# A change to a kernel

A Trainium2 kernel in Tile. Each change is traced through the code before it is run; then its result is given, and at the end why.

## The inputs

From the reference program:

~~~python
D_MODEL = 2048
BATCH = 1
SEQ = 256
DEPTH = 1
EPS = 1e-6
D_MIX = 2 * D_MODEL
CONV_WIDTH = 4
LRU_WIDTH = D_MIX // 2
LRU_HEADS = 16
LRU_HEAD_DIM = LRU_WIDTH // LRU_HEADS
LRU_C = 8.0
SSD_WIDTH = D_MIX - LRU_WIDTH
SSD_HEAD_DIM = 64
SSD_HEADS = SSD_WIDTH // SSD_HEAD_DIM
SSD_GROUPS = 4
HEADS_PER_GROUP = SSD_HEADS // SSD_GROUPS
SSD_STATE = 128
SSD_CHUNK = 128
SSD_GN = SSD_GROUPS * SSD_STATE
XBC_WIDTH = SSD_WIDTH + 2 * SSD_GN
O_LRU_GATE = 0
O_LRU_X = O_LRU_GATE + LRU_WIDTH
O_SSD_Z = O_LRU_X + LRU_WIDTH
O_SSD_XBC = O_SSD_Z + SSD_WIDTH
O_SSD_DT = O_SSD_XBC + XBC_WIDTH
IN_WIDTH = O_SSD_DT + SSD_HEADS
PEER_HEADS = 8
PEER_KEYS = 128
PEER_EXPERTS = PEER_KEYS * PEER_KEYS
PEER_TOPK = 16
PEER_QDIM = 256
PEER_HALF = PEER_QDIM // 2
PEER_BLOCK = 128
kernel_name = "hybrid_rglru_ssd_peer_adaln"
~~~

The reference program's inputs, by name, type and shape:

~~~text
x: float32 [1, 256, 2048]
c: float32 [1, 2048]
w_ada: float32 [1, 2048, 12288]
b_ada: float32 [1, 12288]
norm1_g: float32 [1, 2048]
w_in: float32 [1, 2048, 9248]
lru_conv_w: float32 [1, 4, 2048]
lru_conv_b: float32 [1, 2048]
lru_w_a: float32 [1, 16, 128, 128]
lru_b_a: float32 [1, 16, 128]
lru_w_i: float32 [1, 16, 128, 128]
lru_b_i: float32 [1, 16, 128]
lru_lambda: float32 [1, 2048]
ssd_conv_w: float32 [1, 4, 3072]
ssd_conv_b: float32 [1, 3072]
ssd_dt_bias: float32 [1, 32]
ssd_a_log: float32 [1, 32]
ssd_d: float32 [1, 32]
ssd_norm_g: float32 [1, 2048]
w_out: float32 [1, 4096, 2048]
norm2_g: float32 [1, 2048]
peer_w_q: float32 [1, 2048, 2048]
peer_sub_keys: float32 [1, 8, 2, 128, 128]
peer_u: float32 [1, 16384, 2048]
peer_v: float32 [1, 16384, 2048]
final_norm_g: float32 [2048]
~~~

## The kernel

This version passes the check below. Parts that the changes do not touch are left out, as marked.

~~~python
import math
from contextlib import ExitStack
import concourse.bass as bass
import concourse.tile as tile
from concourse import mybir
from concourse._compat import with_exitstack
# ... lines 7 to 12 stand in the diff
OP = mybir.AluOpType
AX = mybir.AxisListType
T = 256
D = 2048
# ... lines 17 to 26 stand in the diff
for _n, _w in (("c", 16), ("b_ada", 96), ("g1", 16), ("g2", 16), ("lcw", 64), ("lcb", 16),
               ("lba", 16), ("lbi", 16), ("lam", 16), ("scw", 96), ("scb", 24), ("dtb", 1),
               ("alog", 1), ("dsk", 16), ("sng", 16)):
    COLS[_n] = (_off, _w)
# ... lines 31 to 37 stand in the diff
    const = ctx.enter_context(tc.tile_pool(name="const", bufs=1))
    psum = ctx.enter_context(tc.tile_pool(name="psum", bufs=1, space=bass.MemoryType.PSUM))
    wp = ctx.enter_context(tc.tile_pool(name="wp", bufs=1))
    keep = ctx.enter_context(tc.tile_pool(name="keep", bufs=1))
    def bank(n):
        return psum.tile([128, 512], FT, name=f"b{n}")
    def bc(ap, *shape):
        return ap.to_broadcast(list(shape))
    cc = const.tile([128, NCOL], FT, name="cc")
    sp.dma_start(cc, cols)
    def col(name, i=0, n=1):
        o, w = COLS[name]
        return cc[:, o + i:o + i + n]
    ident = const.tile([128, 128], FT, name="ident")
    mask = const.tile([128, 128], FT, name="mask")
    ones = const.tile([128, 128], FT, name="ones")
    epsc = const.tile([128, 1], FT, name="epsc")
    dve.memset(ones, 1.0)
    dve.memset(epsc, EPS)
    pool.affine_select(ident, ones, pattern=[[-1, 128]], compare_op=OP.is_equal, fill=0.0,
                       base=0, channel_multiplier=1)
    pool.affine_select(mask, ones, pattern=[[1, 128]], compare_op=OP.is_ge, fill=0.0,
                       base=0, channel_multiplier=-1)
    items = []
# ... lines 62 to 64 left out
                      for b in range(4)), []) for h in range(2)]
    etiles = [e for e, h in half_in if h == 0]
    for e, h in half_in:
        items.append(w_in[e][:, h * 1024:(h + 1) * 1024])
    korder = list(range(16, 32)) + list(range(16))
    for h in range(2):
        for k in korder:
            items.append(w_out[k * 128:(k + 1) * 128, h * 1024:(h + 1) * 1024])
# ... lines 73 to 94 stand in the diff
        n = st["dma"]
        if n < len(items):
            raws[n] = wp.tile([128, 1024], FT, name="raw", bufs=NRAW)
            sp.dma_start(raws[n], items[n])
            st["dma"] += 1
    def issue_split():
        n = st["split"]
        if n < len(items):
            r = raws.pop(n)
            t = wp.tile([128, 2, 1024], FR, name="hl", bufs=NHL)
            act.activation(t[:, 0], r, AF.Copy)
            dve.tensor_sub(t[:, 1], r, t[:, 0].bitcast(FT))
            hls[n] = t
            st["split"] += 1
            issue_dma()
    def take():
        n = st["use"]
        st["use"] += 1
        return hls.pop(n)
    bg = []
    def bg_step(n=1):
        for _ in range(n):
            if bg:
                bg.pop(0)()
    def softplus(o, x, t):
        dve.scalar_tensor_tensor(t[0], x, -1.0, x, op0=OP.mult, op1=OP.max)
        act.activation(t[0], t[0], AF.Exp, scale=-1.0)
        dve.tensor_scalar(t[1], t[0], 2.0, None, op0=OP.add)
        dve.reciprocal(t[1], t[1])
        dve.tensor_mul(t[0], t[0], t[1])
        dve.tensor_mul(t[1], t[0], t[0])
        dve.tensor_scalar(t[2], t[1], 2.0 / 15, 2.0 / 13, op0=OP.mult, op1=OP.add)
        for d in (11, 9, 7, 5, 3, 1):
            dve.tensor_mul(t[2], t[2], t[1])
            dve.tensor_scalar(t[2], t[2], 2.0 / d, None, op0=OP.add)
        dve.tensor_mul(t[2], t[2], t[0])
        dve.scalar_tensor_tensor(o, x, 0.0, t[2], op0=OP.max, op1=OP.add)
    cact = const.tile([128, 16], FT, name="cact")
# ... lines 133 to 146 stand in the diff
    mod = const.tile([128, 6, 16], FT, name="mod")
    mixs = ExitStack()
    mix = mixs.enter_context(tc.tile_pool(name="mix", bufs=1))
    xx = mix.tile([128, 2, 16, 256], FT, name="xx", tag="Y1")
    for h in range(2):
        sp.dma_start(xx[:, 0, h * 8:(h + 1) * 8, :], xT[:, h * 8:(h + 1) * 8, :])
    p_ss = bank(6)
    for h in range(2):
        for q in range(2):
            s0 = 8 * h + 4 * q
            act.activation(xx[:, 1, s0:s0 + 4, :], xx[:, 0, s0:s0 + 4, :], AF.Square)
    for k in range(16):
        pe.matmul(p_ss[:, :256], ones, xx[:, 1, k, :], start=(k == 0), stop=(k == 15))
    rstd1 = mix.tile([128, 256], FT, name="rstd1", tag="rs")
    act.activation(rstd1, p_ss[:, :256], AF.Sqrt, scale=1.0 / D, bias=epsc)
    dve.reciprocal(rstd1, rstd1)
    for h in range(2):
# ... lines 164 to 214 stand in the diff
            w = adr.pop(u)
            if k == 0:
                ada["acc"] = mix.tile([128, 1024], FT, name="adacc")
                dve.tensor_scalar(ada["acc"], w, cact[:, 0:1], None, op0=OP.mult)
            else:
                a = ada["acc"]
                dve.scalar_tensor_tensor(a, w, cact[:, k:k + 1], a, op0=OP.mult, op1=OP.add)
            ada["use"] += 1
            ada_dma()
# ... lines 224 to 235 stand in the diff
    def mm_in(ps):
        for h in range(2):
            w = take()
            for kk in range(8):
                k = 8 * h + kk
                wh = w[:, 0, kk * 128:(kk + 1) * 128]
                wl = w[:, 1, kk * 128:(kk + 1) * 128]
                pe.matmul(ps, wh, hT[:, k, 0, :], start=(k == 0), stop=False)
                pe.matmul(ps, wh, hT[:, k, 1, :], start=False, stop=False)
                pe.matmul(ps, wl, hT[:, k, 0, :], start=False, stop=(k == 15))
            issue_split()
    def conv(o, ps, wname, wi, bcol):
        w = [col(wname, wi * 4 + i) for i in range(4)]
        act.activation(o, ps, AF.Identity, scale=w[3], bias=bcol)
        for d in (1, 2, 3):
            dve.scalar_tensor_tensor(o[:, d:], ps[:, :T - d], w[3 - d], o[:, d:], op0=OP.mult, op1=OP.add)
    def split_to(hi, lo, src):
        act.activation(hi, src, AF.Copy)
        dve.tensor_sub(lo, src, hi.bitcast(FT))
    S = {}
    def dt_evac(ps):
# ... lines 257 to 270 left out
        def cols_step():
            p = bank(6)
            pv = p[:, :160].rearrange("p (a b) -> p a b", a=5)
            for i, src in enumerate((acsp[:32, :128], acsp[:32, 128:], o[:32, :128], o[:32, 128:],
                                     t2[:32, 2, :128])):
                pe.transpose(pv[:, i, :], src, ident[:32, :32])
            S["cols"] = mix.tile([128, 5, 32], FT, name="scols")
            act.activation(S["cols"], pv, AF.Copy)
        bg.append(cols_step)
    def ssd_steps(g):
        h0 = 8 * g
        xs, zs, B, C = S["xs"], S["zs"], S["B"], S["C"]
        M, CE, R = {}, {}, {}
        ctx_ = {}
        def r_pair(m):
            cl = S["cols"]
            b = bank(3 + m % 2)
            rv = b.rearrange("p (h c l) -> p h c l", h=2, c=2)
            for hh in range(2):
                h = h0 + 2 * m + hh
                pe.matmul(b[:, hh * 256:(hh + 1) * 256], bc(ident[:, h:h + 1], 128, 128), S["acs"],
                          start=True, stop=True)
# ... lines 293 to 303 stand in the diff
            M[m], CE[m] = d, ee
        def y_pair(m):
            b = bank(5 + 2 * (m % 2))
            for hh in range(2):
                q = slice(hh * 64, hh * 64 + 64)
                hc = slice((2 * m + hh) * 64, (2 * m + hh) * 64 + 64)
                pe.matmul(b[q, 0:128], ctx_["xdt"][:, 0, hc], M[m][:, hh, 0], start=True, stop=True)
                pe.matmul(b[q, 128:256], ctx_["xdt"][:, 1, hc], M[m][:, hh, 1], start=True, stop=False)
                pe.matmul(b[q, 128:256], ctx_["st"][:, hc], CE[m][:, hh], start=False, stop=True)
            if m == 0:
                ctx_["y"] = mix.tile([128, 4, 256], FT, name="yv", tag=L[0])
                ctx_["sq"] = mix.tile([128, 4, 256], FT, name="sqv", tag=L[1])
            y = ctx_["y"][:, m]
            dve.scalar_tensor_tensor(y, xs[m], col("dsk", 4 * g + m), b[:, :256], op0=OP.mult, op1=OP.add)
            pool.tensor_tensor(y, y, zs[m], op=OP.mult)
            act.activation(ctx_["sq"][:, m], y, AF.Square)
        def step_a():
            cl = S["cols"]
            xdt = mix.tile([128, 2, 512], FT, name="xdt", tag=L[2])
            xde_st = mix.tile([128, 2, 512], FT, name="xdest", tag=L[4])
            for c in range(2):
                b = bank(6 + c)
# ... lines 326 to 361 left out
        def step_h():
# ... lines 363 to 365 left out
            rs = mix.tile([128, 256], FT, name="rstd", tag="rs")
            act.activation(rs, b[:, :256], AF.Sqrt, scale=1.0 / 512, bias=epsc)
            dve.reciprocal(rs, rs)
            ctx_["rs"] = rs
        def step_i():
            for m in range(4):
                t = ctx_["sq"][:, m]
                dve.scalar_tensor_tensor(t, ctx_["y"][:, m], col("sng", 4 * g + m), ctx_["rs"],
                                         op0=OP.mult, op1=OP.mult)
                split_to(y_ssd[:, 4 * g + m, 0], y_ssd[:, 4 * g + m, 1], t)
        bg.extend([step_a, step_b, step_c, step_d, step_e, step_f, step_g, step_h, step_i])
    LR = {}
    def lru_gates(b, i):
        h = 4 * b + i
        xc = LR["xc"][:, i]
        def go():
            if i == 0:
                LR.update(a=keep.tile([128, 4, 256], FT, name="X0"),
                          m=keep.tile([128, 4, 256], FT, name="X1"),
                          gx=keep.tile([128, 4, 256], FT, name="X2"))
            w = LR["w"].pop(h)
# ... lines 387 to 423 stand in the diff
    LR["w"] = {}
    def lru_w_load():
        nonlocal nw
        if nw < 16:
            t = mix.tile([128, 2, 128], FT, name="wai", bufs=3)
            sp.dma_start(t, lru_w[nw])
            LR["w"][nw] = t
            nw += 1
    for slot, e in enumerate(etiles):
        p = bank(nmm % 3)
# ... lines 434 to 440 stand in the diff
        elif e >= 48:
            if 64 <= e < 68:
                S["B"] = o = mix.tile([128, 256], FT, name="Bt", tag=L[6])
            elif e >= 68:
                S["C"] = o = mix.tile([128, 256], FT, name="Ct", tag=L[7])
            else:
                i = (e - 48) % 4
                if i == 0:
                    t = mix.tile([128, 4, 256], FT, name="xst", tag="xs")
                    S["xs"] = [t[:, k] for k in range(4)]
                o = S["xs"][i]
            conv(o, ps, "scw", e - 48, col("scb", e - 48))
            act.activation(o, o, AF.Silu)
            if 48 <= e < 64 and (e - 48) % 4 == 3:
                t = mix.tile([128, 4, 256], FT, name="zst", tag="zs")
                S["zs"] = [t[:, k] for k in range(4)]
                ssd_steps((e - 48) // 4)
        elif e >= 32:
            act.activation(S["zs"][(e - 32) % 4], ps, AF.Silu)
        elif e >= 16:
            b, i = divmod(e - 16, 4)
            if e == 16:
                for _ in range(3):
                    lru_w_load()
            if i == 0:
                LR["xc"] = mix.tile([128, 4, 256], FT, name="xct", tag="xs")
            conv(LR["xc"][:, i], ps, "lcw", e - 16, col("lcb", e - 16))
            g = lru_gates(b, i)
            def go2(g=g):
                g()
# ... lines 471 to 484 stand in the diff
        x2[i] = keep.tile([128, 4, 256], FT, name=f"X{i}")
# ... lines 486 to 491 stand in the diff
            y = y_ssd[:, k - 16] if k >= 16 else y_lru[k // 2][:, k % 2]
            for d in range(8):
                o = ob[d // 2][:, (d % 2) * 256:(d % 2) * 256 + 256]
                wh = w[:, 0, d * 128:(d + 1) * 128]
                wl = w[:, 1, d * 128:(d + 1) * 128]
                pe.matmul(o, wh, y[:, 0], start=(n == 0 and d % 2 == 0), stop=False, skip_group_check=True)
                pe.matmul(o, wh, y[:, 1], start=False, stop=False, skip_group_check=True)
# ... lines 499 to 509 stand in the diff
                    for i in range(4):
                        x_load(i)
        if h == 0:
            ssq = mix.tile([128, 256], FT, name="ssq", tag="acs")
        else:
            p_ss = bank(0)
            pe.matmul(p_ss[:, :256], ones, ssq, start=True, stop=False)
        for d in range(8):
            k = 8 * h + d
            o = ob[d // 2][:, (d % 2) * 256:(d % 2) * 256 + 256]
            xk = x2[k // 4][:, k % 4]
            dve.scalar_tensor_tensor(xk, o, mod[:, 2, k:k + 1], xk, op0=OP.mult, op1=OP.add)
            sq = mix.tile([128, 256], FT, name="sqo", tag="ri", bufs=2)
            act.activation(sq if (h or d) else ssq, xk, AF.Square)
            if h == 0:
                if d:
# ... lines 526 to 531 stand in the diff
    dve.scalar_tensor_tensor(mod[:, 3], mod[:, 3], 1.0, col("g2", 0, 16), op0=OP.add, op1=OP.mult)
    h2 = keep.tile([128, 16, 2, 256], FR, name="H")
    for k in range(16):
        t = mix.tile([128, 256], FT, name="h2t", tag="ri", bufs=2)
        dve.scalar_tensor_tensor(t, x2[k // 4][:, k % 4], mod[:, 3, k:k + 1], rstd2, op0=OP.mult, op1=OP.mult)
        act.activation(h2[:, k, 0], t, AF.Identity, bias=mod[:, 4, k:k + 1])
        dve.scalar_tensor_tensor(h2[:, k, 1], t, mod[:, 4, k:k + 1], h2[:, k, 0].bitcast(FT),
                                 op0=OP.add, op1=OP.subtract)
    mixs.close()
    pr = ctx.enter_context(tc.tile_pool(name="pr", bufs=1))
    def mm_h2(ps):
        for h in range(2):
            w = take()
            for kk in range(8):
                k = 8 * h + kk
                wh = w[:, 0, kk * 128:(kk + 1) * 128]
                wl = w[:, 1, kk * 128:(kk + 1) * 128]
                pe.matmul(ps, wh, h2[:, k, 0], start=(k == 0), stop=False)
# ... lines 550 to 560 stand in the diff
        def go():
            for tb in range(2):
                b = bank(6 + tb)
                for i in range(4):
                    e = 4 * hq + i
                    pe.matmul(b[:, i * 128:(i + 1) * 128], qT[:, e, tb * 128:(tb + 1) * 128], kT[:, e, :],
                              start=True, stop=True)
                act.activation(sub[tb][:, 4 * hq:4 * hq + 4, :], b.rearrange("p (a b) -> p a b", a=4), AF.Copy)
        return go
    def acc_step(tb, q):
        def go():
            b = bank(tb * 2 + q % 2)
            for i in range(4):
                k = 4 * q + i
                pe.transpose(b[:, i * 128:(i + 1) * 128], x2[k // 4][:, k % 4, tb * 128:(tb + 1) * 128], ident)
            act.activation(acc[tb][:, q * 512:(q + 1) * 512], b, AF.Copy)
        return go
    for e in range(16):
        p = bank(4 + e % 2)
# ... lines 580 to 589 left out
    g2 = [keep.tile([128, 1024], FT, name=f"X{i}") for i in range(2)]
# ... lines 591 to 598 left out
    iota16 = const.tile([128, 128], F16, name="iota16")
    pool.iota(iota, pattern=[[1, 128]], base=0, channel_multiplier=0, allow_small_or_imprecise_dtypes=True)
    pool.iota(iota16, pattern=[[1, 128]], base=0, channel_multiplier=0, allow_small_or_imprecise_dtypes=True)
    iT = pr.tile([128, 256], F16, name="iT")
    jT = pr.tile([128, 256], F16, name="jT")
    gT = pr.tile([128, 2, 256], F16, name="gT")
    NEG = -3.0e38
    def topk_steps(tb):
# ... lines 607 to 617 left out
        def top1(e):
            def go():
                s = sub[tb][:, e, :]
                dve.max(v16[:, e, 0:8], s)
                dve.max_index(x16[:, e, 0:8], v16[:, e, 0:8], s)
                dve.match_replace(s, v16[:, e, 0:8], s, NEG)
                dve.max(v16[:, e, 8:16], s)
                dve.max_index(x16[:, e, 8:16], v16[:, e, 8:16], s)
# ... lines 626 to 631 left out
        def top2(h):
            def go():
                s = candf[:, h, :]
                dve.max(tv[:, h, 0:8], s)
                dve.max_index(tp[:, h, 0:8], tv[:, h, 0:8], s)
                dve.match_replace(s, tv[:, h, 0:8], s, NEG)
                dve.max(tv[:, h, 8:16], s)
                dve.max_index(tp[:, h, 8:16], tv[:, h, 8:16], s)
# ... lines 640 to 652 left out
        def decode(s):
            def go():
                oh = big[1].rearrange("p (h r k) -> p h r k", h=8, r=16)
                dve.tensor_tensor(oh, bc(kf[:, s, :, :, None], 128, 8, 16, 16),
                                  bc(iota[:, None, None, :16], 128, 8, 16, 16), op=OP.is_equal)
                src = xf.rearrange("p (h s) k -> p h s k", s=2)[:, :, s, None, :]
                pool.tensor_tensor(oh, oh, bc(src, 128, 8, 16, 16), op=OP.mult)
                dve.tensor_reduce(ij[:, s], oh, axis=AX.X, op=OP.add)
            return go
        def trans():
            p = bank(6 + tb)
            for i, src in enumerate((ij[:, 0], ij[:, 1], tv)):
                pe.transpose(p[:, i * 128:(i + 1) * 128], src.rearrange("p h k -> p (h k)"), ident)
            s = slice(tb * 128, (tb + 1) * 128)
            act.activation(iT[:, s], p[:, 0:128], AF.Copy)
            act.activation(jT[:, s], p[:, 128:256], AF.Copy)
            act.activation(gT[:, 0, s], p[:, 256:384], AF.Copy)
            dve.tensor_sub(gT[:, 1, s], p[:, 256:384], gT[:, 0, s])
        for e in range(16):
            steps.append(top1(e))
        steps.append(mkcand)
        for h in range(8):
# ... lines 675 to 713 stand in the diff
                w = Wt[b][:, :, n * NG:(n + 1) * NG].rearrange("p j t -> p t j")
# ... lines 715 to 777 stand in the diff
        act.activation(rf[:, tb:tb + 1], rf[:, tb:tb + 1], AF.Sqrt, scale=1.0 / D, bias=epsc)
        dve.reciprocal(rf[:, tb:tb + 1], rf[:, tb:tb + 1])
        dve.scalar_tensor_tensor(acc[tb], acc[tb], rf[:, tb:tb + 1], fg, op0=OP.mult, op1=OP.mult)
        sp.dma_start(out[tb * 128:(tb + 1) * 128, :], acc[tb])
def _layout(inp):
    import numpy as np
    def a(n):
        return np.asarray(inp[n])
    def colmaj(v):
        v = np.asarray(v)
        return v.reshape(-1, 128).T
    def pad128(v):
        o = np.zeros((128, 1), np.float32)
        o[:v.shape[0], 0] = v
        return o
    C = np.ascontiguousarray
    f = {}
    f["xT"] = C(a("x")[0].T.reshape(16, 128, T).transpose(1, 0, 2))
    b_ada = a("b_ada")[0].reshape(6, D)
    secs = (1, 0, 2, 4, 3, 5)
    conv = lambda w: w.T.reshape(-1, 128, 4).transpose(1, 0, 2).reshape(128, -1)
    parts = {
        "c": colmaj(a("c")[0]),
        "b_ada": np.concatenate([colmaj(b_ada[s]) for s in secs], 1),
        "g1": colmaj(a("norm1_g")[0]), "g2": colmaj(a("norm2_g")[0]),
        "lcw": conv(a("lru_conv_w")[0]), "lcb": colmaj(a("lru_conv_b")[0]),
        "lba": a("lru_b_a")[0].T, "lbi": a("lru_b_i")[0].T, "lam": colmaj(a("lru_lambda")[0]),
        "scw": conv(a("ssd_conv_w")[0]), "scb": colmaj(a("ssd_conv_b")[0]),
        "dtb": pad128(a("ssd_dt_bias")[0]), "alog": pad128(a("ssd_a_log")[0]),
        "dsk": colmaj(np.repeat(a("ssd_d")[0], 64)), "sng": colmaj(a("ssd_norm_g")[0]),
# ... lines 808 to 815 stand in the diff
    f["w_in"] = C(wi.reshape(16, 128, NE, 128).transpose(2, 1, 0, 3).reshape(NE, 128, D))
    f["lru_w"] = C(np.stack([a("lru_w_a")[0], a("lru_w_i")[0]], 2))
    f["w_out"] = a("w_out")[0]
    f["w_q"] = C(a("peer_w_q")[0].reshape(16, 128, 16, 128).transpose(2, 1, 0, 3).reshape(16, 128, D))
    f["keys"] = C(a("peer_sub_keys")[0].reshape(16, 128, 128).transpose(2, 0, 1))
    f["u_t"] = C(a("peer_u")[0].reshape(128, 128, 16, 128).transpose(1, 3, 2, 0).reshape(128, 128, D))
    f["v_t"] = C(a("peer_v")[0].reshape(128, 128, D).transpose(1, 0, 2))
    f["fng"] = a("final_norm_g")
    return {k: C(v) for k, v in f.items()}
def kernel(**inputs):
    import concourse.bacc as _bacc
    import concourse.tile as _tile
    from concourse import mybir as _mybir
    from concourse.bass_utils import run_bass_kernel_spmd as _run
    nc = _bacc.Bacc("TRN2", target_bir_lowering=False, num_devices=1)
    arrays = {f"in_{k}": v for k, v in _layout(inputs).items()}
    args = {k[3:]: nc.dram_tensor(k, v.shape, _mybir.dt.from_np(v.dtype), kind="ExternalInput").ap()
# ... lines 833 to 839 stand in the diff
    return r.results[0]["out_0"].reshape(1, T, D)
~~~

## The check

Each version is built for the chip and then run in the instruction-level simulator with its race detector on. The run must end, and the outputs must be finite and agree with the reference within bounds. A version can fail by a data race, a semaphore race, a deadlock, NaN or inf, wrong values, a read of memory that it has not written, or a refusal by the build. The simulator fills memory that was never written with NaN and refuses most reads of bytes that still belong to an earlier tile. Tile gives a tile its slot at its first write; tiles of one tag take their slots in the order in which the code first writes them, while other ready work may be reordered; a deadlock over slots is found when the kernel is built.

## Change 1, to the kernel above

~~~diff
--- before.py
+++ after.py
@@ -7,6 +7,7 @@
 FT = mybir.dt.float32
 FR = mybir.dt.float32r
 F16 = mybir.dt.float16
+F8 = mybir.dt.float8e4
 U32 = mybir.dt.uint32
 I32 = mybir.dt.int32
 AF = mybir.ActivationFunctionType
@@ -17,10 +18,10 @@
 KD = D // 128
 EPS = 1e-6
 NE = 73
-JB = 32
+JB = 16
 NB = 128 // JB
-NRAW = 5
-NHL = 5
+NRAW = 4
+NHL = 4
 GSCALE = 4096.0
 COLS = {}
 _off = 0
@@ -31,7 +32,7 @@
     _off += _w
 NCOL = _off
 @with_exitstack
-def hybrid_kernel(ctx, tc, xT, cols, w_ada_s, w_ada, w_in, lru_w, w_out, w_q, keys, u_t, v_t, fng, out):
+def hybrid_kernel(ctx, tc, xT, cols, w_ada, w_in, lru_w, w_out, w_q, keys, u_t, v_t, fng, out):
     nc = tc.nc
     pe, act, dve, pool, sp = nc.tensor, nc.scalar, nc.vector, nc.gpsimd, nc.sync
     ctx.enter_context(tc.manual_schedule())
@@ -73,22 +74,22 @@
     for e in range(16):
         for h in range(2):
             items.append(w_q[e][:, h * 1024:(h + 1) * 1024])
-    def add_u(js):
-        for j in js:
+    prog = [("U", j) for j in range(3 * JB)]
+    prog += [("V", 0, h, j) for h in range(2) for j in range(JB)]
+    for k in range(3, NB):
+        for i in range(JB):
+            prog.append(("U", k * JB + i))
+            for r in range(2):
+                h, j = divmod(2 * i + r, JB)
+                prog.append(("V", k - 2, h, j))
+    for b in (NB - 2, NB - 1):
+        prog += [("V", b, h, j) for h in range(2) for j in range(JB)]
+    for op in prog:
+        if op[0] == "U":
             for h in range(2):
-                items.append(u_t[j][:, h * 1024:(h + 1) * 1024])
-    def add_v(b, h):
-        for j in range(b * JB, (b + 1) * JB):
-            items.append(v_t[j][:, h * 1024:(h + 1) * 1024])
-    HB = JB // 2
-    add_u(range(JB))
-    for b in range(NB):
-        if b + 1 < NB:
-            add_u(range((b + 1) * JB, (b + 1) * JB + HB))
-        add_v(b, 0)
-        if b + 1 < NB:
-            add_u(range((b + 1) * JB + HB, (b + 2) * JB))
-        add_v(b, 1)
+                items.append(u_t[op[1]][:, h * 1024:(h + 1) * 1024])
+        else:
+            items.append(v_t[op[1] * JB + op[3]][:, op[2] * 1024:(op[2] + 1) * 1024])
     st = {"dma": 0, "split": 0, "use": 0}
     raws, hls = {}, {}
     def issue_dma():
@@ -133,14 +134,11 @@
     act.activation(cact, col("c", 0, 16), AF.Silu)
     lsp = const.tile([128, 16], FT, name="lsp")
     lspn = const.tile([128, 16], FT, name="lspn")
-    lnb = const.tile([128, 32], FT, name="lnb")
     tq = const.tile([128, 5, 16], FT, name="tq")
     dve.tensor_scalar(tq[:, 3], col("lam", 0, 16), -1.0, None, op0=OP.mult)
     softplus(tq[:, 4], tq[:, 3], [tq[:, i] for i in range(3)])
     dve.tensor_scalar(lsp, tq[:, 4], 8.0, None, op0=OP.mult)
     dve.tensor_scalar(lspn, tq[:, 4], -8.0, None, op0=OP.mult)
-    dve.tensor_scalar(lnb[:, :16], col("lba", 0, 16), -1.0, None, op0=OP.mult)
-    dve.tensor_scalar(lnb[:, 16:], col("lbi", 0, 16), -1.0, None, op0=OP.mult)
     nega = const.tile([128, 1], FT, name="nega")
     act.activation(nega, col("alog"), AF.Exp)
     dve.tensor_scalar(nega, nega, -1.0, None, op0=OP.mult)
@@ -164,51 +162,67 @@
         dve.tensor_mul(xx[:, 1, 8 * h:8 * h + 8, :], xx[:, 0, 8 * h:8 * h + 8, :],
                        bc(rstd1[:, None, :], 128, 8, 256))
     hT = keep.tile([128, 16, 2, 256], FR, name="H")
-    p_ad = bank(7)
     ar = {}
     n_a = 32
     def ada_load(n):
-        k, s = divmod(n, 2)
-        ar[n] = wp.tile([128, 16, 128], FT, name="hl", bufs=NHL)
-        sp.dma_start(ar[n].rearrange("p a b -> p (a b)"), w_ada_s[s][k])
+        q, r = divmod(n, 8)
+        sec, c4 = divmod(r, 4)
+        ar[n] = wp.tile([128, 4, 512], FT, name="hl", bufs=NHL)
+        o = (1 - sec) * D + q * 512
+        sp.dma_start(ar[n], w_ada[c4 * 512:(c4 + 1) * 512, o:o + 512].rearrange("(k p) d -> p k d", p=128))
     for n in range(NHL):
         ada_load(n)
     for n in range(n_a):
-        k, s = divmod(n, 2)
+        q, r = divmod(n, 8)
+        sec, c4 = divmod(r, 4)
         w = ar.pop(n)
-        for kc in range(16):
-            pe.matmul(p_ad[:, n:n + 1], w[:, kc, :], cact[:, kc:kc + 1], start=(kc == 0), stop=(kc == 15))
+        if c4 == 0:
+            aa = mix.tile([128, 512], FT, name="aa", bufs=2, tag="ri")
+            dve.tensor_scalar(aa, w[:, 0], cact[:, 0:1], None, op0=OP.mult)
+        for i in range(4):
+            if c4 or i:
+                dve.scalar_tensor_tensor(aa, w[:, i], cact[:, 4 * c4 + i:4 * c4 + i + 1], aa,
+                                         op0=OP.mult, op1=OP.add)
         if n + NHL < n_a:
             ada_load(n + NHL)
         else:
             issue_dma()
-        dve.tensor_add(mod[:, s, k:k + 1], p_ad[:, n:n + 1], col("b_ada", 16 * s + k))
-        if s == 1:
-            dve.scalar_tensor_tensor(mod[:, 0, k:k + 1], mod[:, 0, k:k + 1], 1.0, col("g1", k),
-                                     op0=OP.add, op1=OP.mult)
-            dve.tensor_scalar(xx[:, 0, k, :], xx[:, 1, k, :], mod[:, 0, k:k + 1], mod[:, 1, k:k + 1],
-                              op0=OP.mult, op1=OP.add)
-            act.activation(hT[:, k, 0, :], xx[:, 0, k, :], AF.Copy)
-            dve.tensor_sub(hT[:, k, 1, :], xx[:, 0, k, :], hT[:, k, 0, :].bitcast(FT))
+        if c4 == 3:
+            p = bank(7)
+            for i in range(4):
+                pe.matmul(p[:, i:i + 1], aa[:, i * 128:(i + 1) * 128], ones[:, 0:1], start=True, stop=True)
+            dve.tensor_add(mod[:, sec, 4 * q:4 * q + 4], p[:, :4], col("b_ada", 16 * sec + 4 * q, 4))
+        if r == 7:
+            dve.scalar_tensor_tensor(mod[:, 0, 4 * q:4 * q + 4], mod[:, 0, 4 * q:4 * q + 4], 1.0,
+                                     col("g1", 4 * q, 4), op0=OP.add, op1=OP.mult)
+            for k in range(4 * q, 4 * q + 4):
+                dve.tensor_scalar(xx[:, 0, k, :], xx[:, 1, k, :], mod[:, 0, k:k + 1], mod[:, 1, k:k + 1],
+                                  op0=OP.mult, op1=OP.add)
+                act.activation(hT[:, k, 0, :], xx[:, 0, k, :], AF.Copy)
+                dve.tensor_sub(hT[:, k, 1, :], xx[:, 0, k, :], hT[:, k, 0, :].bitcast(FT))
     for _ in range(NHL):
         issue_split()
-    adq = [(s, h, k) for s in (3, 4, 2, 5) for h in range(2) for k in range(16)]
-    ada = {"dma": 0, "use": 0, "acc": None}
+    adq = [(s, h, k) for s in (2, 3, 4, 5) for h in range(2) for k in range(16)]
+    ada = {"dma": 0, "use": 0, "acc": None, "fin": None, "bank": 7}
     adr = {}
     def ada_dma():
         n = ada["dma"]
         if n < len(adq):
             s, h, k = adq[n]
-            adr[n] = mix.tile([128, 1024], FT, name="adr", bufs=2)
+            adr[n] = mix.tile([128, 1024], FT, name="adr", bufs=3)
             o = {2: 2, 3: 4, 4: 3, 5: 5}[s] * D + h * 1024
             sp.dma_start(adr[n], w_ada[k * 128:(k + 1) * 128, o:o + 1024])
             ada["dma"] += 1
     def ada_step(n=1):
         for _ in range(n):
+            if ada["fin"]:
+                ada["fin"]()
+                ada["fin"] = None
             u = ada["use"]
             if u >= len(adq):
                 return
             if u == 0:
+                ada_dma()
                 ada_dma()
                 ada_dma()
             s, h, k = adq[u]
@@ -224,12 +238,12 @@
             if k == 15:
                 a = ada["acc"]
                 def fin(a=a, s=s, h=h):
-                    p = bank(7)
+                    p = bank(ada["bank"])
                     for i in range(8):
                         pe.matmul(p[:, i:i + 1], a[:, i * 128:(i + 1) * 128], ones[:, 0:1],
                                   start=True, stop=True)
                     dve.tensor_add(mod[:, s, 8 * h:8 * h + 8], p[:, :8], col("b_ada", 16 * s + 8 * h, 8))
-                fin()
+                ada["fin"] = fin
     y_ssd = None
     y_lru = {}
     L = [f"L{i}" for i in range(8)]
@@ -293,11 +307,12 @@
             if m % 2 == 0:
                 ctx_["D"] = mix.tile([128, 2, 512], FT, name="Dm", tag=L[3])
             d = ctx_["D"][:, m % 2].rearrange("p (h c l) -> p h c l", h=2, c=2)
-            cb = cl[:, 0:2, h0 + 2 * m:h0 + 2 * m + 2].rearrange("p c h -> p h c")
-            dve.tensor_tensor(d, rv, bc(cb[:, :, :, None], 128, 2, 2, 128), op=OP.subtract)
+            for hh in range(2):
+                for c in range(2):
+                    k = cl[:, c, h0 + 2 * m + hh:h0 + 2 * m + hh + 1]
+                    dve.tensor_scalar(d[:, hh, c], rv[:, hh, c], k, k, op0=OP.min, op1=OP.subtract)
             ee = mix.tile([128, 2, 128], FT, name="Ee", bufs=2, tag="ri")
             act.activation(ee, rv[:, :, 1, :], AF.Exp)
-            dve.tensor_scalar(d, d, 0.0, None, op0=OP.min)
             act.activation(d, d, AF.Exp)
             pool.tensor_tensor(ee, ee, bc(C[:, None, 128:], 128, 2, 128), op=OP.mult)
             dve.tensor_tensor(d, d, bc(ctx_["cbm"][:, None], 128, 2, 2, 128), op=OP.mult)
@@ -387,37 +402,35 @@
             p = bank(3 + i % 2)
             for s in range(2):
                 pe.matmul(p[:, s * 256:(s + 1) * 256], w[:, s], xc, start=True, stop=True)
-            ri = mix.tile([128, 2, 256], FT, name="ri", bufs=2)
-            for s in range(2):
-                act.activation(ri[:, s], p[:, s * 256:(s + 1) * 256], AF.Exp, scale=-1.0,
-                               bias=lnb[:, 16 * s + h:16 * s + h + 1])
-            dve.tensor_scalar(ri, ri, 1.0, None, op0=OP.add)
-            dve.reciprocal(ri, ri)
-            act.activation(LR["a"][:, i], ri[:, 0], AF.Exp, scale=lspn[:, h:h + 1])
-            th = LR["m"][:, i]
-            act.activation(th, ri[:, 0], AF.Tanh, scale=lsp[:, h:h + 1])
-            pool.tensor_tensor(LR["gx"][:, i], ri[:, 1], xc, op=OP.mult)
-            dn = ri[:, 0]
-            dve.tensor_scalar(dn, th, 1.0, None, op0=OP.add)
-            dve.reciprocal(dn, dn)
-            dve.scalar_tensor_tensor(th, th, 2.0, dn, op0=OP.mult, op1=OP.mult)
+            r, gx = LR["a"][:, i], LR["gx"][:, i]
+            act.activation(r, p[:, :256], AF.Sigmoid, bias=col("lba", h))
+            act.activation(gx, p[:, 256:], AF.Sigmoid, bias=col("lbi", h))
+            act.activation(LR["m"][:, i], r, AF.Tanh, scale=lsp[:, h:h + 1])
+            pool.tensor_tensor(gx, gx, xc, op=OP.mult)
         return go
-    def lru_scan():
-        LR["h"] = keep.tile([128, 4, 256], FT, name="X3")
-        act.activation(LR["m"], LR["m"], AF.Sqrt)
-        pool.tensor_tensor(LR["gx"], LR["gx"], LR["m"], op=OP.mult)
-        for i in range(4):
-            dve.tensor_tensor_scan(LR["h"][:, i], LR["a"][:, i], LR["gx"][:, i], 0.0,
-                                   op0=OP.mult, op1=OP.add)
-    def lru_out(b, i):
-        t = LR["gg"][:, i]
+    def lru_scan(b):
         def go():
-            h = 4 * b + i
-            if h % 2 == 0:
-                y_lru[h // 2] = mix.tile([128, 2, 2, 256], FR, name="ylru", tag=L[h // 2])
-            y = y_lru[h // 2][:, h % 2]
-            pool.tensor_tensor(t, t, LR["h"][:, i], op=OP.mult)
-            split_to(y[:, 0], y[:, 1], t)
+            LR["h"] = hh = keep.tile([128, 4, 256], FT, name="X3")
+            a, m, gx = LR["a"], LR["m"], LR["gx"]
+            for i in range(4):
+                act.activation(a[:, i], a[:, i], AF.Exp, scale=lspn[:, 4 * b + i:4 * b + i + 1])
+            act.activation(hh, a, AF.Square)
+            dve.scalar_tensor_tensor(m, hh, 1.0, m, op0=OP.add, op1=OP.mult)
+            act.activation(m, m, AF.Sqrt)
+            pool.tensor_tensor(gx, gx, m, op=OP.mult)
+            for i in range(4):
+                dve.tensor_tensor_scan(hh[:, i], a[:, i], gx[:, i], 0.0, op0=OP.mult, op1=OP.add)
+        return go
+    def lru_out(b):
+        t, hh = LR["gg"], LR["h"]
+        def go():
+            act.activation(t, t, AF.Gelu_apprx_tanh)
+            for q in range(2):
+                n = 2 * b + q
+                y_lru[n] = y = mix.tile([128, 2, 2, 256], FR, name="ylru", tag=L[n])
+                u = t[:, 2 * q:2 * q + 2]
+                pool.tensor_tensor(u, u, hh[:, 2 * q:2 * q + 2], op=OP.mult)
+                split_to(y[:, :, 0], y[:, :, 1], u)
         return go
     nmm = 0
     nw = 0
@@ -434,7 +447,7 @@
         nmm += 1
         ps = p[:, :256]
         mm_in(ps)
-        bg_step(2 if e in (47, 16, 21, 25, 29) else 1)
+        bg_step(2 if e in (47, 16) else 1)
         if e == 72:
             y_ssd = mix.tile([128, 16, 2, 256], FR, name="yssd", tag="Y1")
             dt_evac(ps)
@@ -471,14 +484,15 @@
                 lru_w_load()
             bg.append(go2)
             if i == 3:
-                bg.append(lru_scan)
+                bg.append(lru_scan(b))
         else:
             b, i = divmod(e, 4)
             if i == 0:
                 LR["gg"] = mix.tile([128, 4, 256], FT, name="ggt", tag="zs")
-            act.activation(LR["gg"][:, i], ps, AF.Gelu_apprx_tanh)
-            bg.append(lru_out(b, i))
-        if slot >= 20:
+            act.activation(LR["gg"][:, i], ps, AF.Copy)
+            if i == 3:
+                bg.append(lru_out(b))
+        if e < 32:
             ada_step(1)
     x2 = {}
     def x_load(i):
@@ -486,6 +500,7 @@
         sp.dma_start(x2[i], xT[:, 4 * i:4 * i + 4, :])
     ssq = None
     for h in range(2):
+        ada["bank"] = (7, 0)[h]
         ob = [bank(n) for n in ((0, 1, 2, 5) if h == 0 else (3, 4, 6, 7))]
         for n, k in enumerate(korder):
             w = take()
@@ -499,11 +514,8 @@
                 pe.matmul(o, wl, y[:, 0], start=False, stop=(n == 31), skip_group_check=True)
             issue_split()
             bg_step()
+            ada_step(2)
             if h == 0:
-                ada_step(2)
-                if n == 12:
-                    while ada["use"] < len(adq):
-                        ada_step()
                 if n == 14:
                     while bg:
                         bg_step()
@@ -526,6 +538,8 @@
                     pool.tensor_tensor(ssq, ssq, sq, op=OP.add)
             else:
                 pe.matmul(p_ss[:, :256], ones, sq, start=False, stop=(d == 7))
+    while ada["use"] < len(adq) or ada["fin"]:
+        ada_step()
     rstd2 = mix.tile([128, 256], FT, name="rstd2", tag="rs")
     act.activation(rstd2, p_ss[:, :256], AF.Sqrt, scale=1.0 / D, bias=epsc)
     dve.reciprocal(rstd2, rstd2)
@@ -550,11 +564,10 @@
                 pe.matmul(ps, wh, h2[:, k, 1], start=False, stop=False)
                 pe.matmul(ps, wl, h2[:, k, 0], start=False, stop=(k == 15))
             issue_split()
-    qk = pr.tile([128, 8192], FT, name="qk", tag="W0")
-    qT = qk[:, :4096].rearrange("p (e t) -> p e t", e=16)
-    kT = qk[:, 4096:6144].rearrange("p (e t) -> p e t", e=16)
+    qT = pr.tile([128, 16, 256], FT, name="qT", tag="W2")
+    kT = pr.tile([128, 16, 128], FT, name="kT", tag="W1")
     sp.dma_start(kT, keys)
-    tk = pr.tile([128, 8192], FT, name="tk", tag="W1")
+    tk = pr.tile([128, 8192], FT, name="tk", tag="A8")
     sub = [tk[:, i * 2048:(i + 1) * 2048].rearrange("p (a b) -> p a b", a=16) for i in range(2)]
     acc = [pr.tile([128, D], FT, name=f"acc{t}") for t in range(2)]
     def sub_step(hq):
@@ -675,39 +688,44 @@
             steps.append(top2(h))
         steps += [soft, decode(0), decode(1), trans]
         return steps
-    Wt = {}
-    NG = 8
+    Wt, Wl, ob = {}, {}, {}
+    NG = 16
+    oh = {}
     def u_slot(j):
         b, jj = divmod(j, JB)
         if jj == 0:
-            Wt[b] = pr.tile([128, JB, 256], FT, name="Wt", tag=f"W{b % 2}")
+            Wt[b] = pr.tile([128, JB, 256], FT, name="Wt", tag=f"W{b % 3}")
         p = bank(4 + j % 2)
         mm_h2(p[:, :256])
         act.activation(Wt[b][:, jj, :], p[:, :256], AF.Gelu_apprx_tanh)
+    def a_step(n):
+        def go():
+            if n == 0:
+                oh["a"] = pr.tile([128, T, 128], F8, name="a8", tag="A8")
+            s = slice(n * 16, (n + 1) * 16)
+            dve.tensor_tensor(oh["a"][:, s], bc(iota16[:, None, :], 128, 16, 128),
+                              bc(iT[:, s, None], 128, 16, 128), op=OP.is_equal, saturate=False)
+        return go
     def g_steps(b):
         pend = {}
         def onehot(n):
-            t0 = n * NG
-            a = pr.tile([128, NG, 128], F16, name="oh", bufs=2)
+            s = slice(n * NG, (n + 1) * NG)
             o = pr.tile([128, NG, 2, JB], F16, name="ohb", bufs=2)
-            dve.tensor_tensor(a, bc(iota16[:, None, :], 128, NG, 128),
-                               bc(iT[:, t0:t0 + NG, None], 128, NG, 128), op=OP.is_equal)
             dve.tensor_tensor(o[:, :, 1, :], bc(iota16[:, None, b * JB:(b + 1) * JB], 128, NG, JB),
-                               bc(jT[:, t0:t0 + NG, None], 128, NG, JB), op=OP.is_equal)
-            pool.tensor_tensor(o[:, :, 0, :], o[:, :, 1, :], bc(gT[:, 0, t0:t0 + NG, None], 128, NG, JB), op=OP.mult)
-            pool.tensor_tensor(o[:, :, 1, :], o[:, :, 1, :], bc(gT[:, 1, t0:t0 + NG, None], 128, NG, JB), op=OP.mult)
-            pend[n] = (a, o)
+                              bc(jT[:, s, None], 128, NG, JB), op=OP.is_equal)
+            pool.tensor_tensor(o[:, :, 0, :], o[:, :, 1, :], bc(gT[:, 0, s, None], 128, NG, JB), op=OP.mult)
+            pool.tensor_tensor(o[:, :, 1, :], o[:, :, 1, :], bc(gT[:, 1, s, None], 128, NG, JB), op=OP.mult)
+            pend[n] = o
         def step(n):
             def go():
                 if n == 0:
                     onehot(0)
-                a, o = pend.pop(n)
+                o = pend.pop(n)
                 if n + 1 < T // NG:
                     onehot(n + 1)
-                p = bank(6 + n % 2)
-                pv = p.rearrange("p (t s j) -> p t s j", t=NG, s=2)
+                pv = bank(6 + n % 2).rearrange("p (t s j) -> p t s j", t=NG, s=2)
                 for t in range(NG):
-                    pe.matmul(pv[:, t], a[:, t], o[:, t], start=True, stop=True)
+                    pe.matmul(pv[:, t], oh["a"][:, n * NG + t], o[:, t], start=True, stop=True)
                 gl = pr.tile([128, NG, JB], FT, name="gl", bufs=2)
                 act.activation(gl, pv[:, :, 1], AF.Copy)
                 dve.tensor_tensor(gl, pv[:, :, 0], gl, op=OP.add)
@@ -715,63 +733,65 @@
                 dve.scalar_tensor_tensor(w, gl, 1.0 / GSCALE, w, op0=OP.mult, op1=OP.mult)
             return go
         return [step(n) for n in range(T // NG)]
-    def v_pass(b, h, nbg=0):
-        ob = [bank(n) for n in range(4)]
-        wl = {}
+    def v_slot(b, h, jj):
         def wsplit(q):
             t = keep.tile([128, 2, 2, 256], FR, name=f"X{2 + q % 2}")
             split_to(t[:, 0], t[:, 1], Wt[b][:, 2 * q:2 * q + 2, :])
-            wl[q] = t
-        wsplit(0)
-        for jj in range(JB):
-            q, r = divmod(jj, 2)
-            if r == 0 and q + 1 < JB // 2:
-                wsplit(q + 1)
-            w = wl[q] if r == 0 else wl.pop(q)
-            v = take()
-            for tb in range(2):
-                s = slice(tb * 128, (tb + 1) * 128)
-                for c in range(2):
-                    o = ob[tb * 2 + c]
-                    vs = slice(c * 512, (c + 1) * 512)
-                    pe.matmul(o, w[:, 0, r, s], v[:, 0, vs], start=(jj == 0), stop=False)
-                    pe.matmul(o, w[:, 0, r, s], v[:, 1, vs], start=False, stop=False)
-                for c in range(2):
-                    vs = slice(c * 512, (c + 1) * 512)
-                    pe.matmul(ob[tb * 2 + c], w[:, 1, r, s], v[:, 0, vs], start=False, stop=(jj == JB - 1))
-            issue_split()
-            bg_step(nbg)
+            Wl[q] = t
+        if jj == 0:
+            for n in range(4):
+                ob[n] = bank(n)
+            wsplit(0)
+        q, r = divmod(jj, 2)
+        if r == 0 and q + 1 < JB // 2:
+            wsplit(q + 1)
+        w = Wl[q] if r == 0 else Wl.pop(q)
+        v = take()
         for tb in range(2):
+            s = slice(tb * 128, (tb + 1) * 128)
             for c in range(2):
                 o = ob[tb * 2 + c]
-                s = slice(h * 1024 + c * 512, h * 1024 + (c + 1) * 512)
-                t = pr.tile([128, 512], FT, name="vt", tag="oh", bufs=2)
-                dve.tensor_tensor(t, o, g2[h][:, c * 512:(c + 1) * 512], op=OP.mult)
-                pool.tensor_tensor(acc[tb][:, s], acc[tb][:, s], t, op=OP.add)
-    t0s, t1s = topk_steps(0), topk_steps(1)
-    bg.extend(t0s + t1s)
-    for j in range(JB):
-        u_slot(j)
-        bg_step(2)
-    while bg:
-        bg_step()
-    bg.extend(g_steps(0))
-    for b in range(NB):
-        if b + 1 < NB:
-            for j in range((b + 1) * JB, (b + 1) * JB + HB):
-                u_slot(j)
-                bg_step(2)
-            while bg:
+                vs = slice(c * 512, (c + 1) * 512)
+                pe.matmul(o, w[:, 0, r, s], v[:, 0, vs], start=(jj == 0), stop=False)
+                pe.matmul(o, w[:, 0, r, s], v[:, 1, vs], start=False, stop=False)
+            for c in range(2):
+                vs = slice(c * 512, (c + 1) * 512)
+                pe.matmul(ob[tb * 2 + c], w[:, 1, r, s], v[:, 0, vs], start=False, stop=(jj == JB - 1))
+        issue_split()
+        if jj == JB - 1:
+            for tb in range(2):
+                for c in range(2):
+                    o = ob.pop(tb * 2 + c)
+                    s = slice(h * 1024 + c * 512, h * 1024 + (c + 1) * 512)
+                    t = pr.tile([128, 512], FT, name="vt")
+                    dve.tensor_tensor(t, o, g2[h][:, c * 512:(c + 1) * 512], op=OP.mult)
+                    pool.tensor_tensor(acc[tb][:, s], acc[tb][:, s], t, op=OP.add)
+    bg.extend(topk_steps(0) + topk_steps(1) + [a_step(n) for n in range(16)])
+    gdone = 0
+    for n, op in enumerate(prog):
+        if op[0] == "U":
+            u_slot(op[1])
+            if op[1] < 3 * JB:
+                bg_step(2 if op[1] < 2 * JB else 3)
+                if op[1] == 2 * JB - 1:
+                    bg.extend(g_steps(0))
+                if op[1] == 3 * JB - 1:
+                    while bg:
+                        bg_step()
+                    bg.extend(g_steps(1) + g_steps(2))
+            else:
+                if op[1] % JB == 0 and op[1] // JB > 3:
+                    bg.extend(g_steps(op[1] // JB - 1))
                 bg_step()
-        v_pass(b, 0)
-        if b + 1 < NB:
-            for j in range((b + 1) * JB + HB, (b + 2) * JB):
-                u_slot(j)
-            bg.extend(g_steps(b + 1))
-        v_pass(b, 1, nbg=1)
-    fg = pr.tile([128, D], FT, name="fg", tag="W0")
+        else:
+            v_slot(*op[1:])
+            if op[1] == 0 or op[1] == NB - 2:
+                if op[1] == NB - 2 and op[2] == 0 and op[3] == 0:
+                    bg.extend(g_steps(NB - 1))
+                bg_step()
+    fg = pr.tile([128, D], FT, name="fg", tag="A8")
     sp.dma_start(fg, bass.AP(tensor=fng.tensor, offset=fng.offset, ap=[[0, 128], [1, D]]))
-    sqf = pr.tile([128, D], FT, name="sqf", tag="W1")
+    sqf = pr.tile([128, D], FT, name="sqf", tag="W0")
     rf = const.tile([128, 2], FT, name="rf")
     for tb in range(2):
         act.activation(sqf, acc[tb], AF.Square, accum_out=rf[:, tb:tb + 1])
@@ -808,8 +828,6 @@
     }
     f["cols"] = C(np.concatenate([parts[n] for n in COLS], 1))
     wa = a("w_ada")[0]
-    f["w_ada_s"] = C(np.stack([wa[:, s * D:(s + 1) * D].reshape(16, 128, 16, 128).transpose(2, 1, 0, 3)
-                               .reshape(16, 128, D) for s in (1, 0)]))
     f["w_ada"] = wa
     wi = np.zeros((D, NE * 128), np.float32)
     wi[:, :a("w_in").shape[2]] = a("w_in")[0]
@@ -833,7 +851,7 @@
             for k, v in arrays.items()}
     o = nc.dram_tensor("out_0", (T, D), FT, kind="ExternalOutput").ap()
     with _tile.TileContext(nc) as tc:
-        hybrid_kernel(tc, args["xT"], args["cols"], args["w_ada_s"], args["w_ada"], args["w_in"],
+        hybrid_kernel(tc, args["xT"], args["cols"], args["w_ada"], args["w_in"],
                       args["lru_w"], args["w_out"], args["w_q"], args["keys"], args["u_t"], args["v_t"],
                       args["fng"], o)
     r = _run(nc, [arrays], core_ids=[0])
~~~

### Trace

1. The diff, in order.
- `F8` is added. `JB` 32→16, so `NB`=8. `NRAW` and `NHL` 5→4. `w_ada_s` is dropped.
- `items` for u/v now follow a list `prog`.
- `lnb` is removed.
- The first adaLN sections become DVE sums in `aa` (tag `ri`), reduced by `ones` matmuls in bank 7.
- `adq` is reordered, `adr` bufs 2→3, `fin` is deferred and takes its bank from `ada["bank"]`.
- `r_pair` uses tensor_scalar min/subtract.
- The LRU gates use Sigmoid/Tanh. `lru_scan` takes `b`, and `lru_out(b)` becomes one step per block.
- Fewer doubled `bg_step`s; `ada_step` runs at `e < 32` and in both output halves.
- `qT` goes to W2, `kT` to W1, `tk` to A8; `Wt` rotates over W0..W2; `a8` is fp8 in A8; `NG`=16.
- `v_slot` replaces `v_pass`, with a new main loop; `fg` goes to A8, `sqf` to W0.

2. Weight stream. `ada_load` fills four `hl` slots of 4·512·4 = 8192 bytes, the size of `[128, 2, 1024]` FR. Trip n=0 pops load 0, reads it, then issues load 4 into its slot; n=27 issues load 31; n=28..31 call `issue_dma` four times, matching `NRAW`=4. Four `issue_split` calls then fill the four `hl` slots. Each later `take` is followed by a split whose slot belongs to the item just read. No first write precedes a reader of its old tile.

3. adaLN values. n=0: q=0, sec=0, c4=0, `o = D`, the scale section, as `secs` begins (1, 0). `aa` is written at c4=0, i=0 and accumulated for the other 15 row chunks with `cact[:, 4*c4+i]`. At c4=3 four matmuls reduce over partitions. n=31: q=3, sec=1, columns 12..15. `mod[:, 0]` is written at r=3 and used at r=7 with `mod[:, 1]` just written. `aa` has 2048 bytes, as the old `ri` tile had. Closed.

4. Does the deferred `fin` meet a held bank? The 32 slots with e<32 consume uses 0..31, which is all of section 2. Its last `fin` runs in the first step of h=0, using bank 7, outside (0,1,2,5); `mod[:, 2]` is read only after that loop. h=0 consumes 32..95. Its pending `fin` runs at the start of h=1 in bank 0, whose old tile was evacuated after h=0, and h=1 holds (3,4,6,7). Uses 96..127 finish at n=15 and the last `fin` at n=16. So the final `while` does nothing and does not overwrite `p_ss` in bank 0 before `rstd2` reads it. `adacc` is read by `fin` at the head of the step, before the next k=0 write.

5. Is `LR["h"]` set when `lru_out(b)` captures it? The etile order lines are left out; `zs` and `xc` use fits blocks of four x tiles, then four gate tiles. Nine SSD steps are queued at e=63. Pops at 44,45,46 are 3, at 47 two, at 16 two: seven. e=17 and 18 take the last two. e=19 pops G0, then queues G3 and S0; e=0,1,2 pop G1..G3; e=3 pops S0 before its evacuation calls `lru_out(0)`. `LR["h"]` exists, exactly in time. e=20 pops out0 before `xc` is rewritten, and e=4 rewrites `gg` after out0. Block 1 runs earlier: S1 at e=5. Block 3's output is popped at n=0 of h=0, before `x_load` takes X3.

6. Gate arithmetic. `m` holds tanh(x), `a` becomes exp(-x), and (1+a²)·tanh x = 1-exp(-2x), the former 2·th/(1+th). Then sqrt, product, scan. `hh` is first written by Square, then overwritten by the scan after `m` consumed it. `r_pair`: min(v,k)-k equals min(v-k,0). Both pointer scalars are fp32, the common dtype that the Trainium skill page on DVE scalar operands demands.

7. PEER ring. Block b uses W(b%3). Ops 0..47 write Wt[0..2]; qT and kT had their readers in `sub_step`, queued earlier (the draining lines are left out; the old qk shared W0 with Wt[0] in the same way). V(0) then consumes Wt[0] before j=48 writes W0. At k=4 W1 follows V(1), finished in k=3; at k=7 W1 follows V(4), finished in k=6. `prog` drives both `items` and the loop, U taking two and V one.

8. Is G multiplied in before V reads? Printed top-k steps are 29 per half, 58; with 16 a_steps and 16 g0 steps, 90. Pops are 32·2+16·3 = 112, and a drain follows at op 47. g1+g2, 32 steps, go in V(0)'s 32 slots. g3 is queued at j=64, with Wt[3] complete, and popped through j=79 before V(3) in k=5. g6 goes through k=7 before V(6). g7 goes in V(6) before V(7). No block is read unscaled or scaled twice.

9. Banks in the main loop: V holds 0..3, U uses 4/5, G 6/7. `pv` is 16·2·16 = 512 fp32, one bank. `wsplit` alternates X2/X3; q+1 overwrites q-1, whose last matmul was the previous slot. `vt` has its own tag, with one buffer ordered by the pool read.

10. A8: `tk` is 32768 bytes, `a8` 256·128 = 32768. a_step follows every top-k step in the queue, and all 16 precede g0. 1 and 0 are exact in fp8. Matmul takes fp8 stationary with fp16 moving; the Trainium skill does not say that a mix is refused. The PSUM output stays fp32.

11. Space in the last phase, in bytes: `wp` 61440→49152; W tags 65536→49152 plus A8 32768; `oh` 4096 gone, `vt` 2048 added; `ohb` and `gl` unchanged at 2048 each; `lnb` -128. Net is +1920. Printed parts (const near 5 KiB, keep 48 KiB, acc 16 KiB, iT/jT/gT 2 KiB) give about 205 KiB against about 208 usable on the skill's SBUF page. The top-k scratch lines are left out, so the total cannot be formed. The mix phase shrinks by 8 KiB.

12. Weighing. Order, slots, banks and arithmetic hold on the printed lines. The riskiest new accesses are the capture of `LR["h"]`, closed by S0's pop at e=3, and the fp8 one-hot, closed by the A8 queue order. Residual doubt lies in the space total and the fp8/fp16 operand pair at build. A pass is expected.

Verdict before the run: it passes the check (chance of passing: 75 in 100).

### Result

The version passed the check.

## Why change 1 passed

A near version deadlocked:

~~~text
DeadlockException: Deadlock detected!
Tile hl_7475 (needed by I-7476, InstActivation from kernel.py::106) is waiting for a slot of tag 'hl' (without tag= or offset=, a tile's tag is its name) of pool 'wp' (bufs=4); all of that tag's slots are held by hl_7325, hl_7360, hl_7395, hl_7430.
Tile b7_7441 (needed by I-7442, InstMatmult from kernel.py::240) is waiting for a slot of tag 'b7' (without tag= or offset=, a tile's tag is its name) of pool 'psum' (bufs=1); all of that tag's slots are held by b7_7159.
[cut]
~~~

From that version to this one (the hunks that bear on the fault; 2 others are left out):

~~~diff
--- before.py
+++ after.py
@@ -204,5 +204,5 @@
         issue_split()
     adq = [(s, h, k) for s in (2, 3, 4, 5) for h in range(2) for k in range(16)]
-    ada = {"dma": 0, "use": 0, "acc": None}
+    ada = {"dma": 0, "use": 0, "acc": None, "fin": None, "bank": 7}
     adr = {}
     def ada_dma():
@@ -216,4 +216,7 @@
     def ada_step(n=1):
         for _ in range(n):
+            if ada["fin"]:
+                ada["fin"]()
+                ada["fin"] = None
             u = ada["use"]
             if u >= len(adq):
@@ -236,10 +239,10 @@
                 a = ada["acc"]
                 def fin(a=a, s=s, h=h):
-                    p = bank(7)
+                    p = bank(ada["bank"])
                     for i in range(8):
                         pe.matmul(p[:, i:i + 1], a[:, i * 128:(i + 1) * 128], ones[:, 0:1],
                                   start=True, stop=True)
                     dve.tensor_add(mod[:, s, 8 * h:8 * h + 8], p[:, :8], col("b_ada", 16 * s + 8 * h, 8))
-                fin()
+                ada["fin"] = fin
     y_ssd = None
     y_lru = {}
@@ -497,4 +501,5 @@
     ssq = None
     for h in range(2):
+        ada["bank"] = (7, 0)[h]
         ob = [bank(n) for n in ((0, 1, 2, 5) if h == 0 else (3, 4, 6, 7))]
         for n, k in enumerate(korder):
~~~

The place most easily broken is the reduction of an adaLN section while the output projection holds its accumulators. In half h=1 `ob` holds banks (3, 4, 6, 7) until all 32 items of `korder` are used.

The near version's `fin` took `bank(7)` at once. Uses 96 to 127 fall in h=1, two per item, so its first reduction there follows use 111, at n=7. The message fits: `b7_7441` waits for the slot of `b7_7159`, likely the accumulator. The gap between the `hl` ids is 35, and 45 from `hl_7430` to `hl_7475`: ten more, as one tile, eight matmuls and one add give. The accumulator's remaining matmuls stand behind I-7442 in PE program order, so bank 7 is never released. They also hold the four `hl` tiles of n=8 to 11, which stops the split I-7476.

`p = bank(ada["bank"])` with `ada["bank"] = (7, 0)[h]` keeps it right: h=1 reduces in bank 0, whose h=0 tile is evacuated and which `ob` does not hold. `p_ss = bank(0)` comes after the loop. The deferred `fin` lands at n=0, 8 and 16. The deciding rule is the message's: `b7` has one slot, still held.

The trace in hindsight. Step 4 decided it: it placed the pending reduction of h=0 and both of h=1 in bank 0, and found the final `while` idle. Recounted, the uses (0 to 31, 32 to 95, 96 to 127), the step 8 counts (58, 90, 112) and the net 1920 bytes hold.



Step 5 rested on the left-out tile order, step 7 on a left-out drain, step 11 on left-out scratch tiles. The result settles the space total and the build's acceptance of an fp8 stationary operand with an fp16 moving one. How that pair behaves on a chip is not run.

To carry over. When a side computation is spread into a loop that holds PSUM accumulators, list the banks held in each half and check that its scratch bank is outside them on every trip where it runs, including a reduction deferred from the previous half.
